# A change to a kernel

A Trainium2 kernel in Tile for eight cores. Each change is traced through the code before it is run; then its result is given, and at the end why.

## The inputs

From the reference program:

~~~python
D_MODEL = 2048
BATCH = 1
SEQ = 256
DEPTH = 2
HEAD_DIM = 128
N_HEADS_TOTAL = D_MODEL // HEAD_DIM
N_HEADS_C = N_HEADS_TOTAL // 4
N_HEADS_A = (N_HEADS_TOTAL - N_HEADS_C) // 2
N_HEADS_B = N_HEADS_TOTAL - N_HEADS_C - N_HEADS_A
DIFF_QK_DIM = HEAD_DIM // 2
WIDTH_A = N_HEADS_A * HEAD_DIM
WIDTH_B = N_HEADS_B * HEAD_DIM
WIDTH_C = N_HEADS_C * HEAD_DIM
MIX_WIDTH = WIDTH_A + WIDTH_B + WIDTH_C
IN_COLS = 3 * WIDTH_A + 3 * WIDTH_B + 2 * WIDTH_C
DILATION_PATTERNS = ((128, 1), (512, 4), (2048, 16))
BLK = 128
CHUNK = 128
ROPE_THETA = 500000.0
ROPE_FRACTION = 4
FFN_DIM = 5632
CONV_WIDTH = 3
EPS = 1e-6
kernel_name = "hybrid_dilated_diff_sgu_convffn"
_first_inputs = setup_float32
_narrow_inputs = setup_float32
~~~

The reference program's inputs, by name, type and shape, before any split over the cores:

~~~text
x: bfloat16 [1, 256, 2048]
norm_mix: bfloat16 [2, 2048]
w_in: bfloat16 [2, 2048, 5632]
lambda_q1: bfloat16 [2, 64]
lambda_k1: bfloat16 [2, 64]
lambda_q2: bfloat16 [2, 64]
lambda_k2: bfloat16 [2, 64]
diff_subln: bfloat16 [2, 128]
sgu_ln_g: bfloat16 [2, 512]
sgu_ln_b: bfloat16 [2, 512]
sgu_w: bfloat16 [2, 4, 128, 128]
sgu_b: bfloat16 [2, 4, 128]
w_out: bfloat16 [2, 2048, 2048]
norm_ffn: bfloat16 [2, 2048]
w_up: bfloat16 [2, 2048, 11264]
conv_w: bfloat16 [2, 3, 11264]
conv_b: bfloat16 [2, 11264]
w_down: bfloat16 [2, 5632, 2048]
norm_final: bfloat16 [2048]
~~~

## The kernel

This version passes the check below. Parts that the changes do not touch are left out, as marked.

~~~python
import math
import numpy as np
import concourse.bass as bass
from concourse import mybir
ALU = mybir.AluOpType
AF = mybir.ActivationFunctionType
AX = mybir.AxisListType
BF = mybir.dt.bfloat16
F32 = mybir.dt.float32
P = 128
NC = 8
D = 2048
S = 256
KT = D // P
FSH = 704
UPW = 1472
FFN = 5632
EPS = 1e-6
NEG = -1e30
ALL = ("core_a", "core_b", "hbm")
def input_shard_spec():
    return {
        "w_out": (None, None, ALL),
        "w_down": (None, ALL, None),
        "norm_ffn": (None, ALL),
        "norm_final": (ALL,),
    }
def _tables():
    def rope(head_dim):
        rd = head_dim // 4
        inv = 1.0 / (500000.0 ** (np.arange(0, rd, 2, dtype=np.float64) / rd))
        ang = np.arange(S, dtype=np.float64)[:, None] * inv[None, :]
        return np.cos(ang).T, np.sin(ang).T
    cos = np.ones((2, P, S), np.float32)
    sin = np.zeros((2, P, S), np.float32)
    perm = np.zeros((2, P, P), np.float32)
    for kind, hd, starts in ((0, 128, (0,)), (1, 64, (0, 64))):
        c, s = rope(hd)
        n = c.shape[0]
        for st in starts:
# ... lines 41 to 73 left out
    mf = np.concatenate([mask[kinds], flags], axis=2)
    return trig.astype(np.float32), mf.astype(np.float32)
def kernel(tc, ins, outs):
    import ml_dtypes
    nc = tc.nc
    V, A, G, T, SY = nc.vector, nc.scalar, nc.gpsimd, nc.tensor, nc.sync
# ... lines 80 to 87 left out
    with (
        tc.tile_pool(name="wts", bufs=1) as wts,
        tc.tile_pool(name="cst", bufs=1) as cst,
        tc.tile_pool(name="net", bufs=1) as net,
        tc.tile_pool(name="act", bufs=2) as act,
        tc.tile_pool(name="pacc", bufs=3, space=bass.MemoryType.PSUM) as pacc,
        tc.tile_pool(name="psc", bufs=1, space=bass.MemoryType.PSUM) as psc,
        tc.tile_pool(name="pmi", bufs=3, space=bass.MemoryType.PSUM) as pmi,
    ):
        xtt = wts.tile([P, 2, D], BF, tag="wup", name="xtt")
        xt = [xtt[:, h] for h in range(2)]
        identt = cst.tile([P, P], BF, name="ident")
        A.dma_start(out=identt[:], in_=d_eye[:, :])
        ident = identt[:]
        g0r = cst.tile([16, P], BF, name="g0r")
        A.dma_start(out=g0r[:], in_=ins["norm_mix"][0].rearrange("(k p) -> k p", p=P))
        rows1 = cst.tile([32, P], BF, name="rows1")
        G.memset(rows1[:], 0.0)
        lamr = cst.tile([2, 4, 64], BF, name="lamr")
        for i, n in enumerate(("lambda_q1", "lambda_k1", "lambda_q2", "lambda_k2")):
            A.dma_start(out=lamr[:, i], in_=ins[n][:, :])
        A.dma_start(out=rows1[0:2, :], in_=ins["diff_subln"][:, :])
        ctab = cst.tile([P, 2 * S + 2 * P], BF, name="ctab")
        trig, tri = ctab, ctab[:, 2 * S + P : 2 * S + 2 * P]
        mflag = cst.tile([P, 3 * P + 8], F32, name="mflag")
        mask, flag = mflag[:, 0 : 3 * P], mflag[:, 3 * P :]
        xo = cst.tile([P, 2, 256], BF, name="xo")
        def load_x(h):
            for c in range(2):
                cs = slice(1024 * c, 1024 * c + 1024)
                SY.dma_start(out=xt[h][:, cs], in_=ins["x"][0, h * P : (h + 1) * P, cs])
        def load_ctab():
            SY.dma_start(out=ctab[:], in_=d_trig[bass.ds(ps_, 1)].rearrange("a p c -> (a p) c"))
        def load_mask():
            SY.dma_start(out=mflag[:], in_=d_mask[bass.ds(ps_, 1)].rearrange("a p c -> (a p) c"))
        def load_xo():
            SY.dma_start(out=xo[:], in_=ins["x"][0].rearrange("(h p) c -> p h c", p=P)[:, :, bass.ds(ps_ * 256, 256)])
# ... lines 125 to 136 left out
        def after(d, *others):
            for o in others:
                tc.add_manual_dep(
                    d.ins, o.ins.name,
                    mybir.DependencyInfo(mybir.DependencyClass.Sync, mybir.DependencyReason.DATA),
                    reason="bound the bulk loads in flight",
                )
        def pull(out, in_, gate=None):
            d = SY.dma_start(out=out, in_=in_)
            lag = inflight[0]
            if len(bulk) >= lag:
                after(d, bulk[-lag])
            if gate is not None:
                after(d, gate)
            bulk.append(d)
        def load_in(l, gate=None):
            for j, off in ((2, voff), (0, qoff), (1, koff)):
                t = wts.tile([P, KT, 256], BF, name=f"win{j}")
                src = ins["w_in"][l].rearrange("(k p) c -> p k c", p=P)
                for c in range(4):
                    pull(t[:, c * 4 : c * 4 + 4, :], src[:, c * 4 : c * 4 + 4, bass.ds(off, 256)], gate if j == 2 and c == 0 else None)
                w_in[l][j] = t
                if l == 0 and j == 2:
                    load_x(1)
                    load_ctab()
                if l == 0 and j == 0:
                    load_mask()
        def load_out(l):
            t = wts.tile([P, KT, 256], BF, name="wout")
            for c in range(4):
                pull(t[:, c * 4 : c * 4 + 4], ins["w_out"][l].rearrange("(k p) c -> p k c", p=P)[:, c * 4 : c * 4 + 4])
            w_out[l] = t
        def load_up(l, grp):
            if l == 0 and grp == 0:
                w_up[0] = w_up[1] = wts.tile([P, KT, UPW], BF, tag="wup", name="wup")
            t = w_up[l]
            src = ins["w_up"][l].rearrange("(k p) c -> p k c", p=P)
            lo, n = 384 * grp, (384, 320)[grp]
            ks = ([0, 2, 4, 6, 8, 10, 12, 14, 16], [0, 3, 6, 9, 12, 16])[grp]
            for k0, k1 in zip(ks, ks[1:]):
                for g in range(2):
                    pull(t[:, k0:k1, g * 768 + lo : g * 768 + lo + n], src[:, k0:k1, bass.ds(ps_ * FSH + g * FFN + lo, n)])
        def fold_up(l):
            t = w_up[l]
            for c in range(2):
                G.tensor_copy(out=t[:, 8 * c : 8 * c + 8, FSH : FSH + 64], in_=t[:, 8 * c : 8 * c + 8, UPW - 64 : UPW])
        wdn = wts.tile([P, 6, D], BF, name="wdn")
        def load_dn(l, gate=None):
            for c in range(2):
                cs = slice(1024 * c, 1024 * c + 1024)
                for k in range(5):
                    pull(wdn[:, k, cs], ins["w_down"][l][k * P : (k + 1) * P, cs], gate if k == 0 and c == 0 else None)
                pull(wdn[0:64, 5, cs], ins["w_down"][l][640:704, cs])
        load_in(0)
        CV = 0
        rows = cst.tile([P, P], BF, name="rows")
        sgw = cst.tile([P, 2, 2, P], BF, name="sgw")
        sgb = cst.tile([1, 2, 2, P], BF, name="sgb")
# ... lines 195 to 197 left out
        def load_sgw(l):
            SY.dma_start(out=sgw[:, l], in_=ins["sgu_w"][l][bass.ds(coff, 2)].rearrange("g i j -> i g j"))
        load_sgw(0)
        SY.dma_start(out=sgb[:], in_=ins["sgu_b"][:, bass.ds(coff, 2), :].unsqueeze(0))
        SY.dma_start(out=rows1[2:6, :], in_=ins["sgu_ln_g"][:, bass.ds(coff * 128, 256)].rearrange("l (m p) -> l m p", p=P))
        SY.dma_start(out=rows1[6:10, :], in_=ins["sgu_ln_b"][:, bass.ds(coff * 128, 256)].rearrange("l (m p) -> l m p", p=P))
        pg_ = G.partition_id()
        grow = cst.tile([P, 256], BF, name="grow")
        def load_rows():
            G.dma_start(out=grow[:], in_=ins["norm_final"][:].unsqueeze(0).broadcast_to([P, 256]))
            G.dma_start(out=rows[88:92, :], in_=ins["norm_ffn"].rearrange("l (m p) -> l m p", p=P))
            for g in range(2):
                o = pg_ * FSH + g * FFN
                G.dma_start(out=rows[CV + 40 * g : CV + 40 * g + 30, :], in_=ins["conv_w"][:, :, bass.ds(o, 640)].rearrange("l k (t p) -> (l k) t p", p=P))
                G.dma_start(out=rows[CV + 40 * g + 30 : CV + 40 * g + 40, :], in_=ins["conv_b"][:, bass.ds(o, 640)].rearrange("l (t p) -> l t p", p=P))
                G.dma_start(out=rows[CV + 80 : CV + 86, 64 * g : 64 * g + 64], in_=ins["conv_w"][:, :, bass.ds(o + 640, 64)].rearrange("l k p -> (l k) p"))
                G.dma_start(out=rows[CV + 86 : CV + 88, 64 * g : 64 * g + 64], in_=ins["conv_b"][:, bass.ds(o + 640, 64)])
            G.dma_start(out=rows[92:94, :], in_=ins["norm_mix"][1][bass.ds(pg_ * 256, 256)].rearrange("(m p) -> m p", p=P))
            G.dma_start(out=rows[94:96, :], in_=ins["norm_final"][:].rearrange("(m p) -> m p", p=P))
        def ccol(l, j, t):
            if t == 5:
                return CV + (80 + l * 3 + j if j < 3 else 86 + l)
            g, t = (0, t) if t < 5 else (1, t - 6)
            return CV + 40 * g + ((l * 3 + j) * 5 + t if j < 3 else 30 + l * 5 + t)
        load_xo()
        load_out(0)
        load_sgw(1)
        load_up(0, 0)
        inflight[0] = 3
        load_up(0, 1)
        ones = cst.tile([P, P], F32, name="ones")
        V.memset(ones[:], 1.0)
        onesb = cst.tile([P, P], BF, name="onesb")
        V.memset(onesb[:], 1.0)
        mhalf = cst.tile([P, 2], F32, name="mhalf")
        V.memset(mhalf[:], -0.5)
        ohalf = cst.tile([P, 2], F32, name="ohalf")
        epsq = cst.tile([1, 2], F32, name="epsq")
        V.memset(epsq[:], (P * EPS) ** 0.5)
        gxf = [net.tile([P, NC * 258], BF, name=f"gx0{h}") for h in range(2)]
        gxa = [t[:, 0 : NC * 256].rearrange("p (r a f) -> p r a f", r=NC, a=2) for t in gxf]
        gxb = [net.tile([P, NC, 2, P], BF, name=f"gx1{h}")[:] for h in range(2)]
        gx = [[gxa, gxb]] * 2
        sq = [[[net.tile([P, NC, 1], F32, name=f"sq{l}{j}{h}") for h in range(2)] for j in range(2)] for l in range(2)]
        fin = [t[:].rearrange("p (r f) -> p r f", r=NC) for t in gxf]
        mixall = [[net.tile([P, NC, 2, P], BF, name=f"mx{h}") for h in range(2)]] * 2
        stat = [[net.tile([P, NC, 2], F32, name=f"st{l}{h}") for h in range(2)] for l in range(2)]
        rso = mixall
        rsi = [[net.tile([P, 16, P], BF, name=f"rsi{h}") for h in range(2)]] * 2
        outsb = [t[:] for t in gxf] + gxb + [t[:] for a in sq for b in a for t in b]
        outsb += [t[:] for t in mixall[0]] + [t[:] for a in stat for t in a]
        with (
            tc.collective(replica_groups=[list(range(8))], shared_outs=outsb, sems=40) as cc,
            tc.manual_schedule(),
        ):
            nsem = [0]
            def gather(dst, src):
                s = cc.sems[nsem[0]]
                nsem[0] += 1
                pat = "R p f -> S p R f" if len(src.shape) == 2 else "R p a f -> S p R a f"
                inc = cc.remote_dma_broadcast_einops(dst, src, remote_sem=s, repeat=pat)
                cc.wait_inc(s, inc, acquire=[dst])
            def rscatter(dst, src):
                s = cc.sems[nsem[0]]
                nsem[0] += 1
                inc = cc.remote_dma_broadcast_einops(dst, src, remote_sem=s, rearrange="R p S f -> S p R f")
                cc.wait_inc(s, inc, acquire=[dst])
            g0 = cst.tile([P, 16], F32, name="g0")
            gx0 = [gx[0][0][h].rearrange("p r a f -> p (r a) f") for h in range(2)]
            xs = [cst.tile([P, 2, P], F32, name=f"xs{h}") for h in range(2)]
            ssq0 = [cst.tile([P, 1], F32, name=f"ssq0{h}") for h in range(2)]
            def start_x(h):
                A.activation(rsi[0][h][:].rearrange("p c f -> p (c f)"), xt[h], AF.Square, scale=D**-0.5, accum_out=ssq0[h][:])
                for c in range(4):
                    tp = pmi.tile([P, 4, P], BF, name="mi")
                    for i in range(4):
                        k = c * 4 + i
                        T.transpose(tp[:, i], xt[h][:, k * P : (k + 1) * P], ident)
                    V.tensor_tensor(out=gx0[h][:, c * 4 : c * 4 + 4], in0=tp[:], in1=g0[:, c * 4 : c * 4 + 4].unsqueeze(2).broadcast_to([P, 4, P]), op=ALU.mult)
            def own_x(h):
                if True:
                    tp = pmi.tile([P, 2, P], BF, name="mi")
                    for i in range(2):
                        T.transpose(tp[:, i], xo[:, h, i * P : (i + 1) * P], ident)
                    V.tensor_copy(out=xs[h][:], in_=tp[:])
            cols = cst.tile([P, P], F32, name="cols")
            cols1 = cst.tile([P, 32], F32, name="cols1")
            nlam = cst.tile([P, 2], F32, name="nlam")
            geff = cst.tile([P, 2], F32, name="geff")
            wmT = [cst.tile([P, 2, P], BF, name=f"wmT{l}") for l in range(2)]
            BT = [cst.tile([P, 2, P], F32, name=f"BT{l}") for l in range(2)]
            def setup_cols():
                cp = pmi.tile([P, P], BF, name="mi")
                T.transpose(cp[:], rows[:], ident)
                V.tensor_copy(out=cols[:], in_=cp[:])
                V.tensor_scalar(out=cols[:, CV + 40 : CV + 80], in0=cols[:, CV + 40 : CV + 80], scalar1=0.5, scalar2=None, op0=ALU.mult)
                V.tensor_scalar(out=cols[64:128, CV + 80 : CV + 88], in0=cols[64:128, CV + 80 : CV + 88], scalar1=0.5, scalar2=None, op0=ALU.mult)
            ls = cst.tile([2, 2], F32, name="ls")
            le = cst.tile([2, 2], F32, name="le")
            lam_dd = []
            def setup_lam1():
                lp = cst.tile([2, 2, 64], F32, name="lp")
                V.tensor_tensor(out=lp[:], in0=lamr[:, 0::2], in1=lamr[:, 1::2], op=ALU.mult)
                V.tensor_reduce(out=ls[:], in_=lp[:], axis=AX.X, op=ALU.add)
            def setup_geff():
                for l in range(2):
                    V.tensor_scalar(out=geff[:, l : l + 1], in0=cols1[:, l : 1 + l], scalar1=(1.0 - lam_init[l]) * P**0.5, scalar2=flag[:, 2:3], op0=ALU.mult, op1=ALU.mult)
                V.tensor_scalar(out=ohalf[:], in0=mhalf[:], scalar1=flag[:, 2:3], scalar2=None, op0=ALU.mult)
                V.tensor_scalar(out=geff[:], in0=geff[:], scalar1=flag[:, 3:4], scalar2=flag[:, 5:6], op0=ALU.add, op1=ALU.mult)
            def setup_lam2a():
                ld = cst.tile([2, 2], F32, name="ld")
                V.tensor_tensor(out=ld[:, 0:1], in0=le[:, 1:2], in1=le[:, 0:1], op=ALU.subtract)
                dd = cst.tile([2, 2], F32, name="dd")
                V.tensor_scalar(out=dd[:], in0=ident[0:2, 0:2], scalar1=ld[:, 0:1], scalar2=None, op0=ALU.mult)
                lam_dd.append(dd)
            def setup_lam2b():
                lq = pmi.tile([P, 2], F32, name="mi")
                T.matmul(lq[:], ones[0:2, :], lam_dd[0][:], start=True, stop=True)
                for l in range(2):
                    V.tensor_scalar(out=nlam[:, l : l + 1], in0=lq[:, l : l + 1], scalar1=-lam_init[l], scalar2=flag[:, 2:3], op0=ALU.add, op1=ALU.mult)
            def setup_rows1():
                cp = pmi.tile([P, 32], BF, name="mi")
                T.transpose(cp[:], rows1[:], ident[0:32, 0:32])
                V.tensor_copy(out=cols1[:], in_=cp[:])
            def setup_sgu1(l):
                wp_ = pmi.tile([P, 2, P], BF, name="mi")
                for s in range(2):
                    T.transpose(wp_[:, s], sgw[:, l, s], ident)
                V.tensor_tensor(out=wmT[l][:], in0=wp_[:], in1=tri.unsqueeze(1).broadcast_to([P, 2, P]), op=ALU.mult)
            def setup_sgu2(l):
                ra = pmi.tile([P, 2, 2, P], F32, name="mi")
                T.matmul(ra[:, 0], onesb[:], wmT[l][:], start=True, stop=True)
                T.matmul(ra[:, 1], onesb[0:1, :], sgb[:, l], start=True, stop=True)
                rb = cst.tile([P, 2, P], F32, name="rb")
                V.tensor_copy(out=rb[:], in_=ra[:, 1])
                for s in range(2):
                    V.scalar_tensor_tensor(out=BT[l][:, s], in0=ra[:, 0, s], scalar=cols1[:, 6 + 2 * l + s : 7 + 2 * l + s], in1=rb[:, s], op0=ALU.mult, op1=ALU.add)
            junk = cst.tile([P, 1], F32, name="junk")
            def spin(n, which=1):
                t = pacc.tile([P, 2, S], F32, name="acc") if which == 2 else psc.tile([P, 2, S], F32, name=f"sc{which}")
                for _ in range(n):
                    T.matmul(t[:, 0, 0:P], onesb[:], ident, start=True, stop=True)
            def warm(fn):
                A.activation(junk[:], ones[:, 0:1], fn)
            def rsqrt(out, x, eps):
                if eps is not None:
                    G.tensor_scalar(out=out, in0=x, scalar1=eps, scalar2=None, op0=ALU.add)
                    x = out
                return G.tensor_tensor(out=out, in0=x, in1=mhalf[:, 0 : x.shape[1]], op=ALU.pow)
            class Rstd:
                def __init__(m, t):
                    m.t = t
                def __getitem__(m, i):
                    return m.t[i]
            def rstd_of(ms, eps=EPS):
                r = act.tile([P, 1], F32, name="rr", bufs=4)
                made = rsqrt(r[:], ms, eps)
                r = Rstd(r)
                r.made = made
                return r
            def diag(r):
                dg = act.tile([P, P], F32, name="dg")
                V.tensor_scalar(out=dg[:], in0=ident, scalar1=r[:], scalar2=None, op0=ALU.mult)
                return dg
            def bcast(dg):
                pr = pmi.tile([P, P], F32, name="mi")
                T.matmul(pr[:], ones[:], dg[:], start=True, stop=True)
                R = act.tile([P, P], F32, name="R", bufs=4)
                V.tensor_copy(out=R[:], in_=pr[:])
                return R
            def rstd_from(sqt):
                tot = act.tile([P, 1], F32, name="tot")
                V.tensor_reduce(out=tot[:], in_=sqt.rearrange("p r o -> p o r"), axis=AX.X, op=ALU.add)
                return rstd_of(tot[:], None)
            kT = [cst.tile([P, 2, S], BF, name="kT")] * 2
            vS = [cst.tile([P, 2, 256], BF, name="vS")] * 2
            ub = [cst.tile([P, 11, S + 2], BF, name=f"ub{l}") for l in range(1)] * 2
            G.memset(ub[0][:, :, 0:2], 0.0)
            hb = [cst.tile([P, 6, P], BF, name=f"hb{h}") for h in range(2)]
            for h in range(2):
                G.memset(hb[h][64:128, 5], 0.0)
            def sumsq(x2):
                pq = pmi.tile([P, 1], F32, name="mi")
                for m in range(2):
                    T.matmul(pq[:], x2[:, m], onesb[:, 0:1], start=(m == 0), stop=(m == 1))
                return pq
            def scaled(h, gcol):
                g = act.tile([P, 2, P], F32, name="xsg")
                for m in range(2):
                    V.tensor_scalar(out=g[:, m], in0=xs[h][:, m], scalar1=cols[:, gcol + m : gcol + m + 1], scalar2=None, op0=ALU.mult)
                return g
            def send_x(h, acc, xsg, gcol, dst, dsq):
                g = act.tile([P, 2, P], BF, name="gxs")
                for m in range(2):
                    V.scalar_tensor_tensor(out=g[:, m], in0=acc[:, m], scalar=cols[:, gcol + m : gcol + m + 1], in1=xsg[:, m], op0=ALU.mult, op1=ALU.add)
                gather(dst, g[:])
                return h, acc, dsq
            def upd(q, pool=False):
                h, acc, dsq = q
                V.tensor_tensor(out=xs[h][:], in0=xs[h][:], in1=acc[:], op=ALU.add)
                x2 = act.tile([P, 2, P], BF, name="x2")
                if pool:
                    G.tensor_tensor(out=x2[:], in0=xs[h][:], in1=xs[h][:], op=ALU.mult)
                else:
                    A.activation(x2[:], xs[h][:], AF.Square)
                return x2, dsq
            def send_sq(x2, dsq):
                pq = sumsq(x2)
                sqs = act.tile([P, 1], F32, name="sqs")
                V.tensor_scalar(out=sqs[:], in0=pq[:], scalar1=1.0 / D, scalar2=EPS / NC, op0=ALU.mult, op1=ALU.add)
                gather(dsq[:], sqs[:])
            def xk(l, j, h, k):
                return gx[l][j][h][:, k // 2, k % 2]
            class Mixer:
                def __init__(m, l, h):
                    m.l, m.h, m.qk = l, h, {}
                    m.nk = (h + 1) * P
                    m.hs = slice(h * P, (h + 1) * P)
                def pre(m):
                    l, h = m.l, m.h
                    m.r = rstd_of(ssq0[h][:]) if l == 0 else rstd_from(sq[l][0][h][:])
                def pre1(m):
                    m.dgr = diag(m.r)
                def pre2(m):
                    h = m.h
                    m.R = bcast(m.dgr)
                    m.cr = act.tile([P, 2, P], BF, name="cr")
                    V.tensor_tensor(out=m.cr[:, 0], in0=trig[:, h * P : (h + 1) * P], in1=m.R[:], op=ALU.mult)
                    V.tensor_tensor(out=m.cr[:, 1], in0=trig[:, S + h * P : S + (h + 1) * P], in1=m.R[:], op=ALU.mult)
                def pv_(m, k0=0, k1=KT):
                    if k0 == 0:
                        m.vac = pacc.tile([P, 256], F32, name="acc")
                    for k in range(k0, k1):
                        T.matmul(m.vac[:], xk(m.l, 0, m.h, k), w_in[m.l][2][:, k, :], start=(k == 0), stop=(k == KT - 1))
                def ev(m):
                    m.gv = act.tile([P, 256], F32, name="gv")
                    st = act.tile([P, 2], F32, name="stl")
                    m.gate_v = A.activation(m.gv[:], m.vac[:], AF.Gelu, scale=m.r[:], accum_out=st[:, 0:1])
                    gj = act.tile([P, 256], BF, name="gj")
                    A.activation(gj[:], m.gv[:], AF.Square, scale=512.0**-0.5, accum_out=st[:, 1:2])
                    gather(stat[m.l][m.h][:], st[:])
                def vs(m, eng=None):
                    if eng is None:
                        A.activation(vS[m.l][:, m.h], m.vac[:], AF.Copy, scale=m.r[:])
                    else:
                        V.tensor_scalar(out=vS[m.l][:, m.h], in0=m.vac[:], scalar1=m.r[:], scalar2=None, op0=ALU.mult)
                def pq_(m, c0=0, c1=4, k0=0, k1=KT):
                    for c in range(c0, c1):
                        if c % 2 == 0 and k0 == 0:
                            m.qk[c // 2] = pacc.tile([P, 2, P], F32, name="acc")
                        for k in range(k0, k1):
                            T.matmul(m.qk[c // 2][:, c % 2], w_in[m.l][c // 2][:, k, (c % 2) * P : (c % 2 + 1) * P], xk(m.l, 0, m.h, k), start=(k == 0), stop=(k == KT - 1))
                def eu(m):
                    m.uR = act.tile([P, 2, P], BF, name="uR")
                    V.tensor_tensor(out=m.uR[:], in0=m.qk[0][:], in1=m.R[:].unsqueeze(1).broadcast_to([P, 2, P]), op=ALU.mult)
                def gelu_u(m):
                    m.gu = act.tile([P, 2, P], BF, name="gu")
                    A.activation(m.gu[:], m.uR[:], AF.Gelu, scale=flag[:, 4:5])
                def raw(m, part):
                    m.rw = m.__dict__.get("rw", {})
                    m.rw[part] = act.tile([P, 2, P], BF, name="raw", bufs=3)
                    m.gate = A.activation(m.rw[part][:], m.qk[part][:], AF.Copy)
                def rope(m, part):
                    m.rope_a(part)
                    m.rope_b(part)
                def rope_a(m, part):
                    l, raw = m.l, m.rw[part]
                    rot = pmi.tile([P, 2, P], F32, name="mi")
                    T.matmul(rot[:], trig[:, 2 * S : 2 * S + P], raw[:], start=True, stop=True)
                    t1 = act.tile([P, 2, P], BF, name="t1")
                    V.tensor_tensor(out=t1[:], in0=raw[:], in1=m.cr[:, 0:1].broadcast_to([P, 2, P]), op=ALU.mult)
                    t2 = act.tile([P, 2, P], BF, name="t2")
                    V.tensor_tensor(out=t2[:], in0=rot[:], in1=m.cr[:, 1:2].broadcast_to([P, 2, P]), op=ALU.mult)
                    m.t12 = t1, t2
                def rope_b(m, part):
                    l = m.l
                    t1, t2 = m.t12
                    if part == 1:
                        V.tensor_tensor(out=kT[l][:, :, m.hs], in0=t1[:], in1=t2[:], op=ALU.add)
                        return
                    qr = act.tile([P, 2, P], BF, name="qr")
                    V.tensor_tensor(out=qr[:], in0=t1[:], in1=t2[:], op=ALU.add)
                    m.qm = act.tile([P, 2, 2, P], BF, name="qm")
                    V.tensor_scalar(out=m.qm[:, 0], in0=qr[:], scalar1=flag[:, 0:1], scalar2=None, op0=ALU.mult)
                    V.tensor_scalar(out=m.qm[:, 1], in0=qr[:], scalar1=flag[:, 1:2], scalar2=None, op0=ALU.mult)
                def sc(m):
                    m.sc_mm()
                    m.sc_t(0)
                    m.sc_t(1)
                def sc_mm(m):
                    nk, l = m.nk, m.l
                    m.mx = act.tile([P, 4], F32, name="mx")
                    m.E = act.tile([P, 2, 2, S], BF, name="E", bufs=1)
                    m.sl = act.tile([P, 4], F32, name="sl")
                    m.dg = act.tile([P, 4, P], BF, name="pdg")
                    m.scs = []
                    for s in range(2):
                        sc = psc.tile([P, 2, S], F32, name=f"sc{s}")
# ... lines 496 to 498 left out
                def sc_t(m, s):
                    nk = m.nk
                    mk = mask[:, 0:P] if m.h == 0 else mask[:, P:]
                    sm = act.tile([P, 2, S], F32, name="sm")
                    for j in range(2):
                        i = 2 * s + j
                        V.tensor_tensor_reduce(
                            out=sm[:, j, 0:nk], in0=m.scs[s][:, j, 0:nk], in1=mk, scale=1.0, scalar=3.0e38,
                            op0=ALU.add, op1=ALU.min, accum_out=m.mx[:, i : i + 1],
                        )
                        A.activation(m.E[:, s, j, 0:nk], sm[:, j, 0:nk], AF.Exp, scale=-1.0, bias=m.mx[:, i : i + 1], accum_out=m.sl[:, i : i + 1])
                def tr(m):
                    m.tr_(0)
                    m.tr_(1)
                def tr_(m, s):
                    h, l = m.h, m.l
                    if s == 0:
                        m.rl = act.tile([P, 4], F32, name="rl")
                        m.tp = pmi.tile([P, 2, 2, P], F32, name="mi")
                        m.pT = act.tile([P, 2, 2, P], BF, name="pT")
                    rl, tp = m.rl, m.tp
                    V.reciprocal(out=rl[:, 2 * s : 2 * s + 2], in_=m.sl[:, 2 * s : 2 * s + 2])
                    if s == 0:
                        V.tensor_scalar(out=m.dg[:, 0], in0=ident, scalar1=rl[:, 0:1], scalar2=None, op0=ALU.mult)
                    else:
                        A.activation(m.dg[:, 2], ident, AF.Copy, scale=rl[:, 2:3])
                    V.tensor_scalar(out=m.dg[:, 2 * s + 1], in0=ident, scalar1=rl[:, 2 * s + 1 : 2 * s + 2], scalar2=nlam[:, l : l + 1], op0=ALU.mult, op1=ALU.mult)
                    for kb in range(h + 1):
                        for j in range(2):
                            T.matmul(tp[:, s, kb], m.E[:, s, j, kb * P : (kb + 1) * P], m.dg[:, 2 * s + j], start=(j == 0), stop=(j == 1))
                def tr2(m):
                    m.tr2_(0)
                    m.tr2_(1)
                def tr2_(m, s):
                    h, pT, tp = m.h, m.pT, m.tp
                    if s == 0 or h == 0:
                        V.tensor_copy(out=pT[:, s, 0 : h + 1], in_=tp[:, s, 0 : h + 1])
                    else:
                        A.activation(pT[:, s, 0 : h + 1], tp[:, s, 0 : h + 1], AF.Copy)
                def pv1(m, dve=False):
                    h, l = m.h, m.l
                    o = pmi.tile([P, 2, P + 1], F32, name="mi")
                    T.matmul(o[:, :, P : P + 1], ones[0:1, :], epsq[:].unsqueeze(2), start=True, stop=True)
                    for s in range(2):
                        for kb in range(h + 1):
                            T.matmul(o[:, s, 0:P], m.pT[:, s, kb], vS[l][:, kb, s * P : (s + 1) * P], start=(kb == 0), stop=(kb == h))
                    os_ = act.tile([P, 2], F32, name="os")
                    oj = act.tile([P, 2, P + 1], BF, name="oj")
                    for s in range(2):
                        if dve:
                            if s == 0:
                                oc = act.tile([P, 2, P + 1], F32, name="oc")
                                V.tensor_copy(out=oc[:], in_=o[:])
                                o = oc
                            V.tensor_tensor_reduce(
                                out=oj[:, s], in0=o[:, s], in1=o[:, s], scale=1.0, scalar=0.0,
                                op0=ALU.mult, op1=ALU.add, accum_out=os_[:, s : s + 1],
                            )
                        else:
                            A.activation(oj[:, s], o[:, s], AF.Square, accum_out=os_[:, s : s + 1])
                    orr = act.tile([P, 2], F32, name="orr")
                    G.tensor_tensor(out=orr[:], in0=os_[:], in1=ohalf[:], op=ALU.pow)
                    m.o, m.orr = o, orr
                def pv2(m):
                    o, orr = m.o, m.orr
                    m.on = act.tile([P, 2, P], BF, name="on")
                    V.tensor_scalar(out=m.on[:, 0], in0=o[:, 0, 0:P], scalar1=orr[:, 0:1], scalar2=None, op0=ALU.mult)
                    V.tensor_scalar(out=m.on[:, 1], in0=o[:, 1, 0:P], scalar1=orr[:, 1:2], scalar2=None, op0=ALU.mult)
                def ln1(m):
                    l, h = m.l, m.h
                    st = stat[l][h]
                    ms = act.tile([P, 6], F32, name="ms")
                    vr = act.tile([P, 1], F32, name="vr")
                    G.tensor_tensor(out=ms[:, 0:2], in0=st[:, 6], in1=st[:, 7], op=ALU.add)
                    G.tensor_scalar(out=ms[:, 2:3], in0=ms[:, 0:1], scalar1=-1.0 / 512, scalar2=None, op0=ALU.mult)
                    G.tensor_tensor(out=ms[:, 3:4], in0=ms[:, 2:3], in1=ms[:, 2:3], op=ALU.mult)
                    G.tensor_tensor(out=ms[:, 4:5], in0=ms[:, 1:2], in1=ms[:, 3:4], op=ALU.subtract)
                    G.tensor_scalar(out=ms[:, 5:6], in0=ms[:, 4:5], scalar1=0.0, scalar2=EPS, op0=ALU.max, op1=ALU.add)
                    G.tensor_tensor(out=vr[:], in0=ms[:, 5:6], in1=mhalf[:, 0:1], op=ALU.pow)
                    m.ms, m.vr = ms, vr
                def ln2(m):
                    ms, vr = m.ms, m.vr
                    m.vh = act.tile([P, 256], BF, name="vh")
                    V.tensor_scalar(out=m.vh[:], in0=m.gv[:], scalar1=ms[:, 2:3], scalar2=vr[:], op0=ALU.add, op1=ALU.mult)
                def y(m):
                    l = m.l
                    yp = pmi.tile([P, 2, P], F32, name="mi")
                    for s in range(2):
                        T.matmul(yp[:, s], m.vh[:, s * P : (s + 1) * P], wmT[l][:, s], start=True, stop=True)
                    m.yp = yp
                def yc_(m):
                    m.yc_a()
                    m.yc_b()
                def yc_a(m):
                    l, yp = m.l, m.yp
                    m.yc = act.tile([P, 2, P], F32, name="yc")
                    for s in range(2):
                        V.scalar_tensor_tensor(out=m.yc[:, s], in0=yp[:, s], scalar=cols1[:, 2 + 2 * l + s : 3 + 2 * l + s], in1=BT[l][:, s], op0=ALU.mult, op1=ALU.add)
                def yc_b(m):
                    V.tensor_tensor(out=m.yc[:], in0=m.yc[:], in1=m.gu[:], op=ALU.mult)
                def join(m):
                    m.join_t()
                    m.join_s()
                def join_t(m):
                    m.op_ = pmi.tile([P, 2, P], BF, name="mi")
                    for s in range(2):
                        T.transpose(m.op_[:, s], m.on[:, s], ident)
                def join_s(m):
                    op_ = m.op_
                    mx_ = act.tile([P, 2, P], BF, name="mix")
                    V.scalar_tensor_tensor(out=mx_[:], in0=op_[:], scalar=geff[:, m.l : m.l + 1], in1=m.yc[:], op0=ALU.mult, op1=ALU.add)
                    gather(mixall[m.l][m.h][:], mx_[:])
            def outproj(l, h):
                acc = pacc.tile([P, 2, P], F32, name="acc")
                for m in range(2):
                    for k in range(KT):
                        T.matmul(acc[:, m], w_out[l][:, k, m * P : (m + 1) * P], mixall[l][h][:, k // 2, k % 2], start=(k == 0), stop=(k == KT - 1))
                return acc
            def outsend(l, h, acc, xsg):
                return send_x(h, acc, xsg, 88 + 2 * l, gx[l][1][h], sq[l][1][h])
            PAIRS = [(0, 6), (1, 7), (2, 8), (3, 9), (4, 10), (5,)]
            class Ffn:
                def __init__(m, l, h):
                    m.l, m.h, m.acc, m.c, m.m1 = l, h, {}, {}, {}
                def pre(m):
                    m.r = rstd_from(sq[m.l][1][m.h][:])
                    m.gate0 = m.r.made
                def pre1(m):
                    m.dgr = diag(m.r)
                def pre2(m):
                    m.R = bcast(m.dgr)
                def mm(m, p, i0=0, i1=2):
                    l, h = m.l, m.h
                    if i0 == 0:
                        m.acc[p] = pacc.tile([P, 2, P], F32, name="acc")
                    acc = m.acc[p]
                    for i, t in list(enumerate(PAIRS[p]))[i0:i1]:
                        o = t * P if t < 6 else 768 + (t - 6) * P
                        for k in range(KT):
                            T.matmul(acc[:, i], w_up[l][:, k, o : o + P], xk(l, 1, h, k), start=(k == 0), stop=(k == KT - 1))
                def ev1(m, p):
# ... lines 640 to 642 left out
                    c = m.c[p] = act.tile([P, 3, P], BF, name="cc", bufs=3)
                    m1 = act.tile([P, 2, P], BF, name="m1")
# ... lines 645 to 651 left out
                def ev1b(m, p):
                    l, h = m.l, m.h
                    u, lo, pr, c, m1 = ub[l], h * P, PAIRS[p], m.c[p], m.m1[p]
                    n = len(pr)
                    for i, t in enumerate(pr):
                        w = lambda j: cols[:, ccol(l, j, t) : ccol(l, j, t) + 1]
                        V.scalar_tensor_tensor(out=c[:, i], in0=u[:, t, lo : lo + P], scalar=w(0), in1=c[:, i], op0=ALU.mult, op1=ALU.add)
                    V.tensor_tensor(out=c[:, 0:n], in0=c[:, 0:n], in1=m1[:, 0:n], op=ALU.add)
                    m.gate = A.activation(c[:, 2], c[:, 0], AF.Tanh, scale=0.5)
                def ev2(m, p):
                    h, c = m.h, m.c[p]
                    V.scalar_tensor_tensor(out=c[:, 2], in0=c[:, 2], scalar=1.0, in1=c[:, 0], op0=ALU.add, op1=ALU.mult)
                    if p < 5:
                        V.tensor_tensor(out=hb[h][:, p], in0=c[:, 2], in1=c[:, 1], op=ALU.mult)
                    else:
                        V.tensor_tensor(out=hb[h][0:64, 5], in0=c[0:64, 2], in1=c[64:128, 0], op=ALU.mult)
            def down(l, h, filler=None, filler2=None, filler0=None):
                accs = {}
                def mms(q, ks):
                    if q not in accs:
                        if q in (1, 2):
                            accs[q] = psc.tile([P, 2, S], F32, name=f"sc{q - 1}")[:].rearrange("p a (b f) -> p (a b) f", b=2)
                        else:
                            accs[q] = pacc.tile([P, 4, P], F32, name="acc")[:]
                            if q == 3:
                                accs[4] = pmi.tile([P, 2, P], F32, name="mi")[:]
# ... lines 678 to 684 left out
                def evac(q):
                    if q == 3:
                        V.tensor_copy(out=rsi[l][h][:, 12:14], in_=accs[q][:, 0:2])
                        A.activation(rsi[l][h][:, 14:16], accs[4], AF.Copy)
                    elif q % 2 == 0:
                        A.activation(rsi[l][h][:, q * 4 : q * 4 + 4], accs[q], AF.Copy)
                    else:
                        V.tensor_copy(out=rsi[l][h][:, q * 4 : q * 4 + 4], in_=accs[q])
# ... lines 693 to 708 left out
            def sum_send(l, h, xsg):
                sm = pacc.tile([P, 2, P], F32, name="acc")
                for r in range(NC):
                    T.matmul(sm[:].rearrange("p m f -> p (m f)"), ident, rso[l][h][:, r].rearrange("p m f -> p (m f)"), start=(r == 0), stop=(r == NC - 1))
                return send_x(h, sm, xsg, 92, gx[1][0][h], sq[1][0][h])
            identF = cst.tile([P, P], F32, name="identF")
            def fin_view(h, m):
                if h == 0:
                    return fin[0]
                lo, n = ((0, 128), (NC * 128, 130))[m]
                return gxf[1][:, lo : lo + NC * n].rearrange("p (r f) -> p r f", r=NC)
            def fin_xs(h, ms):
                sm = pacc.tile([P, len(ms), P], F32, name="acc")
                for i, m in enumerate(ms):
                    T.matmul(sm[:, i], xs[h][:, m], identF[:], start=(i == 0), stop=False)
                return sm
            fin_part = act.tile([P, 2], F32, name="fpart")
            def fin_send(h, ms, sm, last):
                n = len(ms)
                for r in range(NC):
                    for i, m in enumerate(ms):
                        blk = rso[1][h][:, r, m] if h == 0 else rso[1][h][:].rearrange("p r m f -> p (r m) f")[:, m * NC + r]
                        T.matmul(sm[:, i], blk, ident, start=False, stop=(r == NC - 1 and i == n - 1))
                smf = sm[:].rearrange("p m f -> p (m f)")
                fs = act.tile([P, 129], F32, name=f"fs{h}{ms[0]}", bufs=1)
                jk = act.tile([P, 2, P], BF, name="x2")
                part = fin_part[:, ms[0] : ms[0] + 1]
                A.activation(jk[:, 0:n].rearrange("p m f -> p (m f)"), smf, AF.Square, scale=D**-0.5, accum_out=part)
                V.tensor_tensor(out=fs[:, 0 : 64 * n].bitcast(BF), in0=smf, in1=grow[:, ms[0] * P : (ms[0] + n) * P], op=ALU.mult)
                done = None
                if last:
                    if n == 2:
                        V.tensor_scalar(out=fs[:, 64 * n : 64 * n + 1], in0=part, scalar1=EPS / NC, scalar2=None, op0=ALU.add)
                    else:
                        done = V.tensor_scalar(out=fs[:, 64 * n : 64 * n + 1], in0=part, scalar1=fin_part[:, 0:1], scalar2=EPS / NC, op0=ALU.add, op1=ALU.add)
                gather(fin_view(h, ms[0]).bitcast(F32), fs[:, 0 : 64 * n + (1 if last else 0)])
                return done
            def final_out(h, r=None, rate_only=False):
                last = fin_view(h, 1)
                n = last.shape[2]
                r = r or rstd_from(last.bitcast(F32)[:, :, n // 2 - 1 : n // 2])
                if rate_only:
                    return r
                flat = rsi[1][h][:].rearrange("p c f -> p (c f)")
                ob = flat.rearrange("p (r m f) -> p r m f", r=NC, m=2)
                if h == 0:
                    V.tensor_scalar(out=flat.rearrange("p (r f) -> p r f", r=NC), in0=fin[0][:, :, 0:256], scalar1=r[:], scalar2=None, op0=ALU.mult)
                    return flat
                for c in range(4):
                    rs = slice(2 * c, 2 * c + 2)
                    for m in range(2):
                        if c < 3:
                            V.tensor_scalar(out=ob[:, rs, m], in0=fin_view(1, m)[:, rs, 0:P], scalar1=r[:], scalar2=None, op0=ALU.mult)
                        else:
                            A.activation(ob[:, rs, m], fin_view(1, m)[:, rs, 0:P], AF.Copy, scale=r[:])
                    (SY if c < 3 else A).dma_start(out=out[0, h * P : (h + 1) * P, 512 * c : 512 * c + 512], in_=flat[:, 512 * c : 512 * c + 512])
            def down_last():
                h, l, accs = 1, 1, {}
                cts = [[0, 2, 4, 6], [8, 10, 12, 14], [1, 3, 5, 7], [9, 11, 13, 15]]
                def mms(q, ks):
                    if q not in accs:
                        if q in (1, 2):
                            accs[q] = psc.tile([P, 2, S], F32, name=f"sc{q - 1}")[:].rearrange("p a (b f) -> p (a b) f", b=2)
                        else:
                            accs[q] = pacc.tile([P, 4, P], F32, name="acc")[:]
                            if q == 3:
                                accs[4] = pmi.tile([P, 2, P], F32, name="mi")[:]
                    for i, ct in enumerate(cts[q]):
                        for k in ks:
                            T.matmul(
                                accs[4][:, i - 2] if q == 3 and i > 1 else accs[q][:, i], wdn[:, k, ct * P : (ct + 1) * P], hb[h][:, k],
                                start=(k == 0 and (i == 0 or (q == 3 and i == 2))), stop=(k == 5 and (i == 3 or (q == 3 and i == 1))),
                            )
                def half(m):
                    rscatter(
                        rso[1][h][:].rearrange("p r m f -> p (r m) f")[:, m * NC : m * NC + NC],
                        rsi[1][h][:, m * NC : m * NC + NC],
                    )
                for q in range(4):
                    mms(q, range(3))
                mms(0, (3, 4, 5))
                A.activation(rsi[l][h][:, 0:4], accs[0], AF.Copy)
                mms(1, (3, 4, 5))
                V.tensor_copy(out=rsi[l][h][:, 4:8], in_=accs[1])
                half(0)
                mms(2, (3, 4, 5))
                A.activation(rsi[l][h][:, 8:12], accs[2], AF.Copy)
                mms(3, (3, 4, 5))
                V.tensor_copy(out=rsi[l][h][:, 12:14], in_=accs[3][:, 0:2])
                A.activation(rsi[l][h][:, 14:16], accs[4], AF.Copy)
                half(1)
            a, b = Mixer(0, 0), Mixer(0, 1)
            for l in range(2):
                f0, f1 = Ffn(l, 0), Ffn(l, 1)
                if l == 0:
                    warm(AF.Gelu)
                    g0p = pmi.tile([P, 16], BF, name="mi")
                    T.transpose(g0p[:], g0r[:], ident[0:16, 0:16])
                    V.tensor_copy(out=g0[:], in_=g0p[:])
                    start_x(0)
                    a.pre()
                    setup_lam1()
                    a.pre1()
                    a.pv_()
                    start_x(1)
                    b.pre()
                    a.ev()
                    a.vs()
                    b.pre1()
                    b.pv_()
                    a.pre2()
                    b.ev()
                    b.vs()
                    load_rows()
                    a.pq_(0, 1)
                    b.pre2()
                    a.pq_(1, 2)
                    a.raw(0)
                    a.eu()
                    a.gelu_u()
                    b.pq_(0, 1)
                    a.rope(0)
                    b.pq_(1, 2)
                    b.raw(0)
                    b.eu()
                    b.gelu_u()
                    setup_rows1()
                    setup_sgu1(0)
                    A.activation(le[:], ls[:], AF.Exp)
                    a.pq_(2, 3)
                    setup_sgu2(0)
                    setup_geff()
                    a.ln1()
                    a.pq_(3, 4)
                    setup_lam2a()
                    a.raw(1)
                    a.rope(1)
                    b.pq_(2, 3)
                    a.sc()
                    setup_lam2b()
                    b.pq_(3, 4)
                    a.tr_(0)
                    spin(4)
                    a.tr_(1)
                    b.raw(1)
                    spin(3)
                    a.tr2_(0)
                    a.tr2_(1)
                    a.ln2()
                    b.rope_a(0)
                    a.pv1()
                    a.y()
                    a.yc_a()
                    setup_cols()
                    spin(13)
                    a.pv2()
                    a.yc_b()
                    a.join_t()
                    spin(4, 2)
                    a.join_s()
                    b.rope_b(0)
                    b.rope_a(1)
                    b.rope_b(1)
                    own_x(0)
                    x0 = scaled(0, 88)
                    spin(11, 2)
                    b.sc_mm()
                    b.sc_t(0)
                    b.sc_t(1)
                    G.memset(wdn[64:128, 5, :], 0.0)
                    spin(4, 2)
                    o0 = outproj(0, 0)
                    b.tr_(0)
                    warm(AF.Tanh)
                    q0 = outsend(0, 0, o0, x0)
                    b.tr_(1)
                    b.ln1()
                    b.tr2_(0)
                    b.tr2_(1)
                    spin(8)
                    q0 = upd(q0, True)
                    b.ln2()
                    b.pv1()
                    A.activation(identF[:], ident, AF.Copy)
                    b.y()
                    spin(4)
                    send_sq(*q0)
                    b.yc_a()
                    f0.mm(0, 0, 1)
                    b.pv2()
                    b.yc_b()
                    b.join_t()
                    own_x(1)
                    b.join_s()
                    setup_sgu1(1)
                    f0.mm(0, 1, 2)
                    f0.pre()
                    load_dn(l, gate=f0.gate0)
                    f0.pre1()
                    f0.mm(1, 0, 1)
                    f0.pre2()
                    f0.mm(1, 1, 2)
                    setup_sgu2(1)
                    f0.ev1(0)
                    f0.mm(2)
                    f0.ev1(1)
                    f0.ev1b(0)
                else:
                    b = Mixer(1, 1)
                    spin(4)
                    a.rope(1)
                    spin(8)
                    a.ln1()
                    a.sc()
                    b.pv_(0, 12)
                    a.tr_(0)
                    b.pv_(12, 16)
                    a.tr_(1)
                    b.pq_(0, 1, 0, 4)
                    a.tr2_(0)
                    a.tr2_(1)
                    a.ln2()
                    b.pre()
                    a.pv1()
                    a.y()
                    a.yc_a()
                    b.ev()
                    b.pq_(0, 1, 4, 16)
                    a.pv2()
                    a.yc_b()
                    b.pre1()
                    b.pq_(1, 2)
                    a.join()
                    b.raw(0)
                    b.pre2()
                    b.eu()
                    b.gelu_u()
                    b.pq_(2, 3)
                    b.rope(0)
                    b.pq_(3, 4)
                    b.raw(1)
                    warm(AF.Exp)
                    b.vs()
                    x0 = scaled(0, 90)
                    o0 = outproj(1, 0)
                    q0 = outsend(1, 0, o0, x0)
                    b.rope(1)
                    q0 = upd(q0, True)
                    b.ln1()
                    spin(6, 2)
                    b.sc_mm()
                    spin(6, 2)
                    b.sc_t(0)
                    send_sq(*q0)
                    b.sc_t(1)
                    f0.mm(0, 0, 1)
                    b.tr_(0)
                    f0.mm(0, 1, 2)
                    b.tr_(1)
                    b.tr2()
# ... lines 969 to 1022 left out
                def fill0():
                    f1.pre2()
                    f1.ev1(0)
                    f1.ev1(1)
                    f1.ev1b(0)
                    f1.ev1b(1)
                    f1.ev2(0)
# ... lines 1030 to 1058 left out
                if l == 0:
                    load_up(1, 1)
                    a = Mixer(1, 0)
                    def fill():
                        warm(AF.Gelu)
                        a.pv_(0, 4)
                    def fill2():
                        a.pre()
                        a.pre1()
# ... lines 1068 to 1072 left out
                    a.vs()
                    a.pq_(0, 1)
                    a.pq_(1, 2)
                    a.raw(0)
                    q1 = upd(sum_send(l, 1, x1))
                    a.eu()
                    a.gelu_u()
                    a.pq_(2, 3)
                    a.rope(0)
                    a.pq_(3, 4)
                    a.raw(1)
                    warm(AF.Exp)
                    send_sq(*q1)
                else:
# ... lines 1087 to 1095 left out
~~~

## The check

Each version is built for the chip and then run in the instruction-level simulator with its race detector on. The run must end, and the outputs must be finite and agree with the reference within bounds. A version can fail by a data race, a semaphore race, a deadlock, NaN or inf, wrong values, a read of memory that it has not written, or a refusal by the build. The simulator fills memory that was never written with NaN and refuses most reads of bytes that still belong to an earlier tile. Tile gives a tile its slot at its first write; tiles of one tag take their slots in the order in which the code first writes them, while other ready work may be reordered; a deadlock over slots is found when the kernel is built.

## Change 1, to the kernel above

~~~diff
--- before.py
+++ after.py
@@ -325,11 +325,16 @@
                     T.transpose(wp_[:, s], sgw[:, l, s], ident)
                 V.tensor_tensor(out=wmT[l][:], in0=wp_[:], in1=tri.unsqueeze(1).broadcast_to([P, 2, P]), op=ALU.mult)
             def setup_sgu2(l):
+                sgu2b(l, sgu2a(l))
+            def sgu2a(l):
                 ra = pmi.tile([P, 2, 2, P], F32, name="mi")
                 T.matmul(ra[:, 0], onesb[:], wmT[l][:], start=True, stop=True)
                 T.matmul(ra[:, 1], onesb[0:1, :], sgb[:, l], start=True, stop=True)
                 rb = cst.tile([P, 2, P], F32, name="rb")
                 V.tensor_copy(out=rb[:], in_=ra[:, 1])
+                return ra, rb
+            def sgu2b(l, rab):
+                ra, rb = rab
                 for s in range(2):
                     V.scalar_tensor_tensor(out=BT[l][:, s], in0=ra[:, 0, s], scalar=cols1[:, 6 + 2 * l + s : 7 + 2 * l + s], in1=rb[:, s], op0=ALU.mult, op1=ALU.add)
             junk = cst.tile([P, 1], F32, name="junk")
@@ -828,37 +833,39 @@
                     a.gelu_u()
                     b.pq_(0, 1)
                     a.rope(0)
+                    a.pq_(2, 3)
                     b.pq_(1, 2)
                     b.raw(0)
                     b.eu()
                     b.gelu_u()
+                    a.pq_(3, 4)
+                    a.raw(1)
+                    A.activation(le[:], ls[:], AF.Exp)
                     setup_rows1()
                     setup_sgu1(0)
-                    A.activation(le[:], ls[:], AF.Exp)
-                    a.pq_(2, 3)
-                    setup_sgu2(0)
-                    setup_geff()
                     a.ln1()
-                    a.pq_(3, 4)
+                    a.rope(1)
+                    rab = sgu2a(0)
                     setup_lam2a()
-                    a.raw(1)
-                    a.rope(1)
-                    b.pq_(2, 3)
+                    b.pq_(2, 3, 0, 6)
                     a.sc()
                     setup_lam2b()
-                    b.pq_(3, 4)
+                    b.pq_(2, 3, 6, 16)
+                    b.pq_(3, 4, 0, 5)
                     a.tr_(0)
-                    spin(4)
+                    b.pq_(3, 4, 5, 10)
                     a.tr_(1)
+                    b.pq_(3, 4, 10, 16)
                     b.raw(1)
-                    spin(3)
                     a.tr2_(0)
                     a.tr2_(1)
                     a.ln2()
-                    b.rope_a(0)
+                    sgu2b(0, rab)
                     a.pv1()
                     a.y()
+                    b.rope_a(0)
                     a.yc_a()
+                    setup_geff()
                     setup_cols()
                     spin(13)
                     a.pv2()
~~~

### Trace

**Step 1. Hunks.**
- Hunk 1 splits `setup_sgu2(l)` into `sgu2a` (a `pmi` tile `ra`, tag "mi", a full 2 KiB; the `cst` tile `rb`; two matmuls and one copy) and `sgu2b` (two `scalar_tensor_tensor` into `BT[l]`, reading `cols1`).
- Hunk 2, first part: `a.pq_(2, 3)` moves between `a.rope(0)` and `b.pq_(1, 2)`. `a.pq_(3, 4)`, `a.raw(1)` and the `le` Exp move above `setup_rows1()`. Tags: "acc", "raw".
- Second part: `a.rope(1)` now precedes `sgu2a(0)`, and `setup_sgu2(0)` leaves its old place. `setup_geff()` also leaves it and reappears after `a.yc_a()`. It writes `geff` and `ohalf`.
- Third part: `b.pq_` on c=2 is cut at k=6, and on c=3 at k=5 and k=10. `spin(4)` and `spin(3)` go. `b.rope_a(0)` moves behind `a.y()`. `sgu2b(0, rab)` sits before `a.pv1()`.

**Step 2. Cut accumulation groups: is any k lost, or any tile renewed midway?**
For c=2: `b.pq_(2, 3, 0, 6)` meets `c % 2 == 0 and k0 == 0`, so it makes `qk[1]` and runs k=0..5 with start at k=0. `b.pq_(2, 3, 6, 16)` fails that test, keeps the tile, and runs k=6..15 with stop at 15. For c=3 the pieces are 0..4, 5..9 and 10..15, with start only at k=0.
The c=3 start clears the has_written bits of the whole bank, as the Trainium skill's PSUM page states, but the c=2 group has already reached k=15 by then. Between the cuts, TensorE writes `sc` tiles, `lq` and `tp`, which come from other pools and so lie in other banks. All 16 values of k are summed once.

**Step 3. "acc" slots (3): can the earlier `a.qk[1]` block?**
First-write order is vac_a, vac_b, a.qk0, b.qk0, a.qk1, b.qk1. b.qk0 needs vac_a freed by `a.ev()` and `a.vs()`. a.qk1 needs vac_b freed by `b.ev()` and `b.vs()`. All of these are on ScalarE ahead of `a.raw(0)`. b.qk1 needs a.qk0, freed by `a.raw(0)` and `a.eu()`, both written earlier. No slot depends on a later instruction.

**Step 4. "mi" slots (3) with `ra` held longer.**
From `setup_rows1` on, the tiles are cp, wp_, rot(a,1), `ra`, `lq`, `tp`, o, `yp`, rot(b,0).
At `lq`, only `ra` need still be live, since rot(a,1) ends at the `t2` product in `a.rope(1)`. `tp` makes at most three with `ra` and `lq`, and `lq` ends in `setup_lam2b`. Before o, VectorE has `tr2_` and then `sgu2b(0, rab)`, which frees `ra`; its inputs come from matmuls already ahead on TensorE. Then o, `yp` and rot(b,0) fill three slots. rot(b,0) is freed by `t2` in `b.rope_a(0)`, and `yp` by `yc_a`, both before `setup_cols` asks for one. No cycle arises.

**Step 5. `sgu2b` operands.**
In `sgu2b`, `in0=ra[:, 0, s]` is PSUM and `in1=rb[:, s]` is SBUF, so there is one PSUM tensor input. `cols1` is written by `setup_rows1()` earlier, and `wmT[0]` by `setup_sgu1(0)` before `sgu2a(0)`. `BT[0]` is first read in `a.yc_a()`, after `sgu2b`. For l=1 the wrapper passes `ra, rb` straight through, and `rb`'s single slot was last read by `sgu2b(0)`, long before.

**Step 6. `raw`, rope and lambda.**
"raw" has 3 buffers, and its order is a0, b0, a1, b1. b1 takes a0's place, whose readers are in `a.rope(0)`. `a.raw(1)` follows `a.pq_(3, 4)`, so both halves of a.qk1 exist.
`a.rope(1)` writes `kT` columns 0..127 before `a.sc()`. The body of `sc_mm` is partly left out, but the write still comes first. `b.rope_a(0)` sets `b.t12`, which `b.rope_b(0)` uses before `b.rope_a(1)` replaces it.
`le` is written from `ls` (`setup_lam1`, earlier) and read in `setup_lam2a()`, later. `nlam` comes from `setup_lam2b()`, still ahead of `a.tr_(0)`. These reads all follow their writes.

**Step 7. `setup_geff` moved: who needs its outputs before the new place?**
It writes two tiles. `geff` is read in `join_s` through `scalar=geff[:, m.l : m.l + 1]`; `a.join_s()` follows the new call, so that one is served.
The second is `V.tensor_scalar(out=ohalf[:], in0=mhalf[:], scalar1=flag[:, 2:3], ...)`. Its reader is in `pv1`: `G.tensor_tensor(out=orr[:], in0=os_[:], in1=ohalf[:], op=ALU.pow)`.
The new order is:
- `sgu2b(0, rab)`
- `a.pv1()`: GpSimd reads `ohalf`
- `a.y()`, `b.rope_a(0)`, `a.yc_a()`
- `setup_geff()`: VectorE writes `ohalf`

Is `ohalf` initialised elsewhere? The declaration reads `ohalf = cst.tile([P, 2], F32, name="ohalf")`, and the next lines make and memset `epsq`. `mhalf`, `ones` and `onesb` each get a memset; `ohalf` gets none. No other printed line writes it. The excerpts left out before the declaration cannot name it, and none is left out in the l=0 sequence between the declaration and `a.pv1()` except the three lines inside `sc_mm`, which are not guessed at.
In the old order `setup_geff()` stood well before `a.pv1()`, so the write came first. Now the first access to `ohalf` in traced order is a read of all 128 × 2 elements.

**Step 8. Could scheduling rescue it?**
Dependencies follow the traced accesses, so the VectorE write is a write after that read and has to wait for it. The write therefore cannot come earlier on any schedule, and the block runs under `tc.manual_schedule()`. The exponent bytes are unwritten when GpSimd takes them. If the read were let through, they would be NaN and pass through `orr` into `on` and the mix. The read itself comes before that.

**Step 9. Remaining places.**
The removed `spin` calls only wrote an `sc1` tile that nothing reads; no wait with a purpose of its own goes with them. `a.ln1()` still precedes `a.ln2()`, and its operands are `stat`, `mhalf` and its own tiles. `setup_cols()` stays in place relative to its readers.

**Step 10. Weighing.**
Slots, accumulation groups, lambda and the sgu split all hold. One fault is certain on every schedule: `a.pv1()` reads `ohalf`, which `setup_geff()` fills only afterwards. The expected first failure is the report of a read of never-written memory. NaN would only be its consequence, and a refusal while building, because the tile has no slot at that read, is a lesser possibility.

Verdict before the run: it reads memory that it has not written, or goes out of bounds (chance of passing: 3 in 100).

### Result

The version read memory that it had not written, or went out of bounds.

~~~text
concourse.bass_interp.WorkerFailure: Worker process crashed during simulation: 1 (exit code 1), 3 (exit code 1), 5 (exit code 1), 6 (exit code 1), 8 (exit code 1)
Worker 1 raised RuntimeError: Attempt to read data for sbuf tensor ohalf_206 (id: 27) accessed memory that's uninitialized
(The other workers' errors are in this exception's `raised`, and on stderr.)
~~~

## Trying a fix

Step 7 found it: the message's `ohalf_206` is the tile `ohalf`, read as the pow exponent in `a.pv1()` before `setup_geff()` writes it. The repair must supply that write first. Moving the whole call directly ahead of `a.pv1()` needs no split and still leaves it late.

~~~diff
--- before.py
+++ after.py
@@ -862,9 +862,9 @@
                     a.ln2()
                     sgu2b(0, rab)
+                    setup_geff()
                     a.pv1()
                     a.y()
                     b.rope_a(0)
                     a.yc_a()
-                    setup_geff()
                     setup_cols()
                     spin(13)
~~~

VectorE now fills `ohalf` from `mhalf` and `flag` before GpSimd reads it, and `geff` before `a.join_s()`. `cols1` comes from `setup_rows1()`, far ahead. The moved call takes no PSUM slot and waits for nothing later, so it should add no cycle. What remains is a fault hidden behind the crash, in the longer life of `ra` or the cut `b.pq_` groups; the counts of steps 2 to 4 speak against it. Chance of passing: 88 in 100.

The patched version passed the check.

The run confirms that the earlier `setup_geff()` suffices and that the longer-held `ra` and the cut `b.pq_` groups hid no second failure here; no run tested a hunk alone, and the patched version was not run on a chip. The patch cures the fault. It gives up part of the delay of the `geff` writes, which `a.join_s()` needs only later; moving the `ohalf` line alone would have kept it.

## Why change 1 failed

The deciding rule comes from the code's order and the check's message: for a read such as GpSimd's pow here, the bytes of the tile that it reads must be written before it, and a write traced after that read cannot serve it. Before the change, `setup_geff()` stood ahead of `a.ln1()`, and so well ahead of `a.pv1()`; nothing else protected the read.

On a chip (not run) the exponent would be whatever the bytes held, so layer 0's first half would likely be scaled wrongly. The checker is not merely objecting.

The trace in hindsight. The forecast was right, by the real cause. Step 7 decided it: it separated the two outputs of `setup_geff`, found `geff` served, and looked for another initialiser. One sentence of step 7 is too strong: a function defined in lines left out before the declaration could still name `ohalf` if it were called later. Step 7 also set aside the three left-out lines of `sc_mm`, but its conclusion needs them not to write `ohalf`, since `a.sc()` runs before `a.pv1()`. The message shows that bytes of `ohalf` were still unwritten at a read of it, so the conclusion stands.

The result settles step 10's doubt: the build accepted the kernel and the simulator stopped at the read. The patched version keeps the slots, the cuts and the sgu split, and it passed, which agrees with the conclusions of steps 2 to 5. Step 6 touched the left-out lines of `sc_mm`, and its conclusion does not rest on their content.

To carry over. When a setup helper that writes several tiles is moved later in a schedule, list every tile it writes and find the first reader of each; checking only the tile it is named after misses a passenger such as `ohalf`.
